# A change to a kernel

A Trainium2 kernel in Tile for eight cores. Each change is traced through the code before it is run; then its result is given, and at the end why.

## The inputs

From the reference program:

~~~python
D_MODEL = 2048
BATCH = 1
SEQ = 256
DEPTH = 2
N_MIXERS = 2
N_S5 = (DEPTH + 1) // 2
N_CONV = DEPTH // 2
S5_GROUP = 16
S5_GROUPS = D_MODEL // S5_GROUP
S5_STATE = 64
S5_CHUNK = 128
DT_MIN = 1e-3
DT_MAX = 1e-1
CONV_WIDTH = 31
D_FF = ((8 * D_MODEL + 3 * 256 - 1) // (3 * 256)) * 256
ALPHA = (2 * DEPTH) ** 0.25
BETA = (8 * DEPTH) ** -0.25
LN_EPS = 1e-5
N_MOD = 6
kernel_name = 'hybrid_s5_conformer_conv_deepnorm_adaln'
_drawn_inputs = setup_float32
def setup_float32(seed: int = 0) -> dict:
    key = jax.random.key(0)
    ks = jax.random.split(key, 24)
    f32 = jnp.float32
    D, G, P, I, F, W = D_MODEL, S5_GROUPS, S5_STATE, S5_GROUP, D_FF, CONV_WIDTH
    nrm = lambda k, shape, s: jax.random.normal(k, shape, f32) * s
    n_idx = jnp.arange(P, dtype=f32)
    return {
        'x': nrm(ks[0], (BATCH, SEQ, D), 1.0),
        'c': nrm(ks[1], (BATCH, D), 1.0),
        'ada_w': nrm(ks[2], (DEPTH, D, N_MOD * D), 0.1 * D ** -0.5),
        'ada_b': nrm(ks[3], (DEPTH, N_MOD * D), 0.01),
        'ln_g': 1.0 + nrm(ks[4], (DEPTH, 2, D), 0.01),
        'ln_b': nrm(ks[5], (DEPTH, 2, D), 0.01),
        's5_lam_re': -0.5 + nrm(ks[6], (N_S5, G, P), 0.01),
        's5_lam_im': math.pi * n_idx + nrm(ks[7], (N_S5, G, P), 0.01),
        's5_log_dt': jax.random.uniform(ks[8], (N_S5, G), f32, math.log(DT_MIN), math.log(DT_MAX)),
        's5_b_re': nrm(ks[9], (N_S5, G, P, I), (2 * I) ** -0.5),
        's5_b_im': nrm(ks[10], (N_S5, G, P, I), (2 * I) ** -0.5),
        's5_c_re': nrm(ks[11], (N_S5, G, I, P), (2 * P) ** -0.5),
        's5_c_im': nrm(ks[12], (N_S5, G, I, P), (2 * P) ** -0.5),
        's5_d': nrm(ks[13], (N_S5, D), 1.0),
        's5_w_glu': nrm(ks[14], (N_S5, D, 2 * D), BETA * D ** -0.5),
        'cv_w_pw1': nrm(ks[15], (N_CONV, D, 2 * D), D ** -0.5),
        'cv_w_dw': nrm(ks[16], (N_CONV, W, D), W ** -0.5),
        'cv_b_dw': nrm(ks[17], (N_CONV, D), 0.01),
        'cv_norm_g': 1.0 + nrm(ks[18], (N_CONV, D), 0.01),
        'cv_norm_b': nrm(ks[19], (N_CONV, D), 0.01),
        'cv_w_pw2': nrm(ks[20], (N_CONV, D, D), BETA * D ** -0.5),
        'ffn_w_gu': nrm(ks[21], (DEPTH, D, 2 * F), D ** -0.5),
        'ffn_w_down': nrm(ks[22], (DEPTH, F, D), BETA * F ** -0.5),
    }
def setup_float32(seed=0):
    import zlib
    import numpy as np
    out = dict(_drawn_inputs(seed))
    spreads = {}
    factors = {'ada_b': 6.92,
     'ln_g': 2.769,
     'ln_b': 2.701,
     's5_lam_re': 64.0,
     's5_lam_im': 64.0,
     's5_log_dt': 64.0,
     's5_b_re': 64.0,
     's5_b_im': 64.0,
     's5_c_re': 64.0,
     's5_c_im': 64.0,
     'cv_b_dw': 8.0,
     'cv_norm_g': 64.0,
     'cv_norm_b': 64.0}
    for name, (base, spread) in spreads.items():
        noise = np.random.default_rng([zlib.crc32(name.encode()), seed]).standard_normal(out[name].shape)
        drawn = base * np.exp(spread * noise) if base else spread * noise
        out[name] = __import__('jax').numpy.asarray(drawn.astype(out[name].dtype))
    for name, factor in factors.items():
        out[name] = (out[name] * factor).astype(out[name].dtype)
    return out
def setup_inputs():
    return {k: jnp.asarray(v).astype(jnp.bfloat16) for k, v in setup_float32(0).items()}
~~~

## The kernel

This version passes the check below. Parts that the changes do not touch are left out, as marked.

~~~python
import math
from concourse import bass, mybir
BF = mybir.dt.bfloat16
F32 = mybir.dt.float32
I32 = mybir.dt.int32
I16 = mybir.dt.int16
ALU = mybir.AluOpType
ACTF = mybir.ActivationFunctionType
AX = mybir.AxisListType
GROUPS = [list(range(8))]
CORES = ("core_a", "core_b", "hbm")
D = 2048
# ... lines 13 to 15 left out
W = 31
ALPHA = 4 ** 0.25
EPS = 1e-5
# ... lines 19 to 36 left out
def kernel(tc, ins, outs):
    from contextlib import ExitStack
    with ExitStack() as es:
        _kernel(tc, ins, outs, es)
def _kernel(tc, ins, outs, es):
    nc = tc.nc
    V, S, G, PE, SP = nc.vector, nc.scalar, nc.gpsimd, nc.tensor, nc.sync
    sync_dep = mybir.DependencyInfo(mybir.DependencyClass.Sync, mybir.DependencyReason.DATA)
    cpool = es.enter_context(tc.sbuf_pool(name="const", bufs=1))
    spool = es.enter_context(tc.sbuf_pool(name="scr", bufs=1))
    wpool = es.enter_context(tc.sbuf_pool(name="wts", bufs=1))
    psum = es.enter_context(tc.psum_pool(name="ps", bufs=1))
    def ct(shape, dt, name):
        return cpool.tile(shape, dt, name=name, tag=name)
    def st(shape, dt, tag, bufs=2):
        return spool.tile(shape, dt, name=tag, tag=tag, bufs=bufs)
    def mmps(shape=(128, 512), dt=F32):
        return psum.tile(list(shape), dt, name="mm", tag="mm", bufs=6)
    def auxps(shape=(128, 512), dt=F32):
        return psum.tile(list(shape), dt, name="aux", tag="aux", bufs=2)
    pid = SP.partition_id()
    identf = ct([128, 128], F32, "identf")
    G.memset(identf[:], 0.0)
    G.affine_select(out=identf[:], in_=identf[:], compare_op=ALU.not_equal, fill=1.0, base=0, pattern=[[-1, 128]], channel_multiplier=1)
    ident = ct([128, 128], BF, "ident")
    V.tensor_copy(ident[:], identf[:])
    NK = 41
    kvi = ct([128, NK], F32, "kvi")
    G.iota(kvi[:, 0:9], [[1, 9]], base=0, channel_multiplier=0, allow_small_or_imprecise_dtypes=True)
    G.iota(kvi[:, 9:41], [[8, 32]], base=0, channel_multiplier=0, allow_small_or_imprecise_dtypes=True)
    vrow = ct([128, 128], BF, "vrow")
# ... lines 68 to 85 stand in the diff
    lamrow = ct([8, 2, 128], BF, "lamrow")
    S.dma_start(out=lamrow[:, 0, :], in_=ins["s5_lam_re"][0].rearrange("(a e) p -> a (e p)", e=2))
    S.dma_start(out=lamrow[:, 1, :], in_=ins["s5_lam_im"][0].rearrange("(a e) p -> a (e p)", e=2))
    dtrow = ct([8, 2], BF, "dtrow")
    S.dma_start(out=dtrow[:], in_=ins["s5_log_dt"][0].rearrange("(a e) -> a e", e=2))
    braw = ct([128, 2, 8, 16], BF, "braw")
    S.dma_start(out=braw[:, 0], in_=ins["s5_b_re"][0].rearrange("(a e) p i -> (e p) a i", e=2))
    S.dma_start(out=braw[:, 1], in_=ins["s5_b_im"][0].rearrange("(a e) p i -> (e p) a i", e=2))
    craw = ct([128, 2, 2, 2, 64], BF, "craw")
    for ri, nm in enumerate(("s5_c_re", "s5_c_im")):
        src = ins[nm][0].rearrange("(h g) o p -> (g o) h p", h=2)
        S.dma_start(out=craw[:, ri, :, 0, :], in_=src)
    xtok = ct([128, 2, 256], BF, "xtok")
    S.dma_start(out=xtok[:], in_=ins["x"][0].rearrange("(b p) n -> p b n", p=128))
    OFF = {}
    o = 24
    for nm, n in (("s5_d", 2), ("ln_g", 8), ("ln_b", 8), ("cv_b_dw", 2), ("cv_w_dw", 62), ("cv_norm_g", 2), ("cv_norm_b", 2)):
        OFF[nm] = o
        o += n
    def load_vrow():
        own = bass.ds(pid * 256, 256)
        SP.dma_start(out=vrow[0:24, :], in_=ins["ada_b"].rearrange("l (m n) -> (l m) n", m=6)[:, own].rearrange("a (j n) -> a j n", n=128))
        G.dma_start(out=vrow[24:26, :], in_=ins["s5_d"].rearrange("l (j n) -> (l j) n", n=128))
        for nm in ("ln_g", "ln_b"):
            SP.dma_start(out=vrow[OFF[nm] : OFF[nm] + 8, :], in_=ins[nm].rearrange("l t n -> (l t) n")[:, own].rearrange("a (j n) -> a j n", n=128))
# ... lines 111 to 118 stand in the diff
        for q in range(2):
            t = slot()[:, 0:2048].rearrange("p (k n) -> p k n", k=8)
            for e in range(2):
                wload(t[:, 4 * e : 4 * e + 4], src[:, 8 * q + 4 * e : 8 * q + 4 * e + 4, :])
            ts.append(t)
        return lambda k, c: ts[k // 8][:, k % 8, 128 * c : 128 * c + 128]
    def load_ada(l, m):
        return load_mat(ins["ada_w"][l, :, bass.ds(pid * 256 + m * 2048, 256)])
    def load_cols(w, off):
        return load_mat(w[:, bass.ds(pid * 256 + off, 256)])
    def load_gu(l):
        ts = []
        for q in range(8):
            t = slot()[:, 0:2816].rearrange("p (k n) -> p k n", k=2)
            for gv in range(2):
                src = ins["ffn_w_gu"][l, 256 * q : 256 * q + 256, bass.ds(pid * FL + gv * FF, FL)]
                wload(t[:, :, gv * FL : gv * FL + FL], src.rearrange("(k p) n -> p k n", p=128))
            ts.append(t)
        return ts
    def load_down(l):
        ts = []
        for q in range(4):
            t = slot()
            w = ins["ffn_w_down"][l, :, 512 * q : 512 * q + 512]
            for a, b in ((0, 3), (3, 5)):
                wload(t[:, 512 * a : 512 * b].rearrange("p (k n) -> p k n", k=b - a), w[64 + 128 * a : 64 + 128 * b].rearrange("(k p) n -> p k n", p=128))
            wload(t[64:128, 2560:3072], w[0:64, :])
            ts.append(t)
        return ts
    w_sc = load_ada(0, 1)
    load_vrow()
    nrow = ct([32, 128], BF, "nrow")
    for i, nm in enumerate(("cv_norm_g", "cv_norm_b")):
        G.dma_start(out=nrow[16 * i : 16 * i + 16, :], in_=ins[nm][0].rearrange("(k n) -> k n", n=128))
    w_sh = load_ada(0, 0)
    w_gt = load_ada(0, 2)
    ps = auxps()
    PE.matmul(ps[:, 0:16], lhsT=crow[:], rhs=ident[0:16, 0:16], start=True, stop=True)
    cth = ct([128, 16], F32, "cth")
    S.activation(cth[:], ps[:, 0:16], ACTF.Tanh, scale=0.5)
    ch = ct([128, 16], F32, "ch")
    V.tensor_scalar(out=ch[:], in0=ps[:, 0:16], scalar1=0.5, scalar2=None, op0=ALU.mult)
    cact = ct([128, 16], BF, "cact")
    V.scalar_tensor_tensor(out=cact[:], in0=cth[:], scalar=1.0, in1=ch[:], op0=ALU.add, op1=ALU.mult)
    ldt = ct([8, 2, 64], BF, "ldt")
    V.tensor_copy(ldt[:], dtrow[:].unsqueeze(2).broadcast_to([8, 2, 64]))
    ps = auxps()
    PE.matmul(ps[:, 0:8], lhsT=lamrow[:, 0, :], rhs=ident[0:8, 0:8], start=True, stop=True)
    PE.matmul(ps[:, 8:16], lhsT=lamrow[:, 1, :], rhs=ident[0:8, 0:8], start=True, stop=True)
    PE.matmul(ps[:, 16:24], lhsT=ldt[:].rearrange("a e p -> a (e p)"), rhs=ident[0:8, 0:8], start=True, stop=True)
# ... lines 169 to 171 left out
    S.activation(dt[:], ps[:, 16:24], ACTF.Exp)
    lrt = ct([128, 2, 8], F32, "lrt")
    V.tensor_tensor(out=lrt[:], in0=lam[:], in1=dt[:].unsqueeze(1).broadcast_to([128, 2, 8]), op=ALU.mult)
# ... lines 175 to 178 left out
    CW2 = 2 * math.pi - CW1
    PI_ = 3.1415925
    def tables_a(a, b):
# ... lines 182 to 184 left out
        V.tensor_tensor(out=angr[:, k], in0=lrt[:, 0, :].unsqueeze(1).broadcast_to(sh_), in1=kb, op=ALU.mult)
        S.activation(Emag[:, k], angr[:, k], ACTF.Exp)
        V.tensor_tensor(out=ang[:, k], in0=lrt[:, 1, :].unsqueeze(1).broadcast_to(sh_), in1=kb, op=ALU.mult)
        V.tensor_scalar(out=nr[:, k], in0=ang[:, k], scalar1=1.0 / (2 * math.pi), scalar2=MAGIC, op0=ALU.mult, op1=ALU.add)
        V.tensor_scalar(out=nr[:, k], in0=nr[:, k], scalar1=MAGIC, scalar2=None, op0=ALU.subtract)
        V.scalar_tensor_tensor(out=ang[:, k], in0=nr[:, k], scalar=-CW1, in1=ang[:, k], op0=ALU.mult, op1=ALU.add)
        V.scalar_tensor_tensor(out=ang[:, k], in0=nr[:, k], scalar=-CW2, in1=ang[:, k], op0=ALU.mult, op1=ALU.add)
        V.tensor_scalar(out=ang[:, k], in0=ang[:, k], scalar1=PI_, scalar2=-PI_, op0=ALU.min, op1=ALU.max)
    def tables_b(a, b):
        k = slice(a, b)
        S.activation(sn[:, k], ang[:, k], ACTF.Sin)
        S.activation(cs[:, k], ang[:, k], ACTF.Sin, scale=0.5)
        S.activation(cs[:, k], cs[:, k], ACTF.Square)
        V.tensor_scalar(out=cs[:, k], in0=cs[:, k], scalar1=-2.0, scalar2=1.0, op0=ALU.mult, op1=ALU.add)
# ... lines 199 to 201 left out
    V.tensor_tensor(out=pw[:, 0], in0=Emag[:, 0:9, :], in1=cs[:, 0:9, :], op=ALU.mult)
    V.tensor_tensor(out=pw[:, 1], in0=Emag[:, 0:9, :], in1=sn[:, 0:9, :], op=ALU.mult)
    pwx = st([128, 2, 9, 8, 16], BF, "gz1", 1)
    S.copy(pwx[:, 0], pw[:, 0].unsqueeze(3).broadcast_to([128, 9, 8, 16]))
    G.tensor_copy(pwx[:, 1], pw[:, 1].unsqueeze(3).broadcast_to([128, 9, 8, 16]))
    den = ct([128, 2, 8], F32, "den")
    V.tensor_tensor(out=den[:], in0=lam[:], in1=lam[:], op=ALU.mult)
    rden = ct([128, 8], F32, "rden")
    V.tensor_tensor(out=rden[:], in0=den[:, 0], in1=den[:, 1], op=ALU.add)
    V.reciprocal(rden[:], rden[:])
    rl = ct([128, 2, 8], F32, "rl")
    V.tensor_tensor(out=rl[:], in0=lam[:], in1=rden[:].unsqueeze(1).broadcast_to([128, 2, 8]), op=ALU.mult)
    am1 = ct([128, 8], F32, "am1")
    V.tensor_scalar(out=am1[:], in0=pw[:, 0, 1, :], scalar1=1.0, scalar2=None, op0=ALU.subtract)
# ... lines 216 to 218 left out
    V.tensor_tensor(out=cf[:, 0], in0=am1[:], in1=rl[:, 0], op=ALU.mult)
    V.tensor_tensor(out=tcf[:, 0], in0=ai1, in1=rl[:, 1], op=ALU.mult)
    V.tensor_tensor(out=cf[:, 1], in0=ai1, in1=rl[:, 0], op=ALU.mult)
    V.tensor_tensor(out=tcf[:, 1], in0=am1[:], in1=rl[:, 1], op=ALU.mult)
    V.tensor_tensor(out=cf[:, 0], in0=cf[:, 0], in1=tcf[:, 0], op=ALU.add)
    V.tensor_tensor(out=cf[:, 1], in0=cf[:, 1], in1=tcf[:, 1], op=ALU.subtract)
# ... lines 225 to 229 left out
    V.tensor_tensor(out=tB[0][:], in0=braw[:, 0], in1=cr_, op=ALU.mult)
    V.tensor_tensor(out=tB[1][:], in0=braw[:, 1], in1=ci_, op=ALU.mult)
    V.tensor_tensor(out=tB[2][:], in0=braw[:, 1], in1=cr_, op=ALU.mult)
    V.tensor_tensor(out=tB[3][:], in0=braw[:, 0], in1=ci_, op=ALU.mult)
    V.tensor_tensor(out=Bb[:, 0], in0=tB[0][:], in1=tB[1][:], op=ALU.subtract)
    V.tensor_tensor(out=Bb[:, 1], in0=tB[2][:], in1=tB[3][:], op=ALU.add)
    sZ = [128, 8, 8, 16]
    def pbc(ri, k0):
# ... lines 238 to 251 stand in the diff
    ps = auxps((128, 2, 2, 128), BF)
    for ri in range(2):
        for h in range(2):
            PE.transpose(ps[:, ri, h, :], craw[:, ri, h].rearrange("p d q -> p (d q)"), ident[:])
    for ri in range(2):
        for e in range(2):
            pp = slice(64 * e, 64 * e + 64)
            src = ps[pp, ri].rearrange("p h (a e o) -> p (h a) e o", a=4, e=2)[:, :, e, :]
            V.tensor_copy(Cc[pp, ri], src)
            V.tensor_scalar(out=Cp[pp, ri, :, e], in0=src, scalar1=1.0 - 2.0 * ri, scalar2=None, op0=ALU.mult)
    ps = auxps()
    PE.matmul(ps[:, 0:128], lhsT=vrow[:], rhs=ident[:], start=True, stop=True)
    vec = ct([128, 128], F32, "vec")
    S.copy(vec[:], ps[:, 0:128])
    ps = auxps()
    PE.matmul(ps[:, 0:32], lhsT=nrow[:], rhs=ident[0:32, 0:32], start=True, stop=True)
    cvn = ct([128, 2, 16], F32, "cvn")
    V.tensor_copy(cvn[:], ps[:, 0:32].rearrange("p (a k) -> p a k", a=2))
    def vcol(nm, idx=0):
        return vec[:, OFF[nm] + 2 * idx : OFF[nm] + 2 * idx + 2]
    mods = [ct([128, 6, 2], F32, f"mod{l}") for l in range(2)]
    def gemv(l, m, w):
        ps = auxps()
        for j in range(2):
            for k in range(16):
                PE.matmul(ps[:, j : j + 1], lhsT=w(k, j), rhs=cact[:, k : k + 1], start=(k == 0), stop=(k == 15))
        V.tensor_tensor(out=mods[l][:, m, :], in0=ps[:, 0:2], in1=vec[:, 12 * l + 2 * m : 12 * l + 2 * m + 2], op=ALU.add)
        return mods[l][:, m, :]
    def plus1(t, name, scale=1.0):
        r = ct([128, 2], F32, name)
        V.tensor_scalar(out=r[:], in0=t, scalar1=1.0, scalar2=scale, op0=ALU.add, op1=ALU.mult)
        return r
    def gb(l, which, sc1, sh, name):
        g = ct([128, 2], F32, name + "g")
        b = ct([128, 2], F32, name + "b")
        V.tensor_tensor(out=g[:], in0=vcol("ln_g", 2 * l + which), in1=sc1[:], op=ALU.mult)
        V.tensor_tensor(out=b[:], in0=vcol("ln_b", 2 * l + which), in1=sc1[:], op=ALU.mult)
        V.tensor_tensor(out=b[:], in0=b[:], in1=sh, op=ALU.add)
        return g, b
    H = 128
    FM = 264
# ... lines 293 to 304 stand in the diff
        sq = st([128, 2, H], F32, "sq")
        S.activation(sq[:], z, ACTF.Square)
        return sq
    def stats_mm(z, sq, dst):
# ... lines 309 to 335 stand in the diff
        dg = st([128, 2, H], F32, "dg")
        V.tensor_scalar(out=dg[:, 0, :], in0=identf[:], scalar1=y[:], scalar2=None, op0=ALU.mult)
        V.tensor_scalar(out=dg[:, 1, :], in0=identf[:], scalar1=nm[:], scalar2=None, op0=ALU.mult)
        ps = auxps()
        PE.matmul(ps[:, 0:256], lhsT=onesf[:], rhs=dg[:].rearrange("p a t -> p (a t)"), start=True, stop=True)
        ab = st([128, 2, H], dt_, "ab" if dt_ == F32 else "abb", 2)
        S.copy(ab[:], ps[:, 0:256].rearrange("p (a t) -> p a t", a=2))
        return ab
    def new_msg(gp, bp, hf):
        msg = st([128, FM], I16, "msg")
        if hf == 0:
            m = msg[:, 0:260].bitcast(BF).rearrange("p (j n) -> p j n", j=2)
            V.tensor_copy(m[:, :, 128], gp[:])
            V.tensor_copy(m[:, :, 129], bp[:])
        else:
            V.memset(msg[:, 0:260].rearrange("p (j n) -> p j n", j=2)[:, :, 128:130], 0)
        return msg
    def fill_msg(msg, z, gp):
        for j in range(2):
            V.tensor_scalar(out=msg[:, 130 * j : 130 * j + 128].bitcast(BF), in0=z[:, j, :], scalar1=gp[:, j : j + 1], scalar2=None, op0=ALU.mult)
    def mstat(t):
        return t[..., 260:264].bitcast(F32)
    def zk(zall, hf, k):
        r, j = divmod(k, 2)
        n = 130 if hf == 0 else 128
        return zall[:, r, 130 * j : 130 * j + n].bitcast(BF)
    def ztiles():
        return [st([128, 8, FM], I16, f"gz{h}", 1) for h in range(2)]
    def ytiles():
        return [st([128, 8, 256], BF, f"gy{h}", 1) for h in range(2)]
# ... lines 366 to 368 left out
        V.tensor_scalar(out=g[:], in0=vcol("ln_g", 2 * l + which), scalar1=ALPHA, scalar2=None, op0=ALU.mult)
        V.tensor_scalar(out=b[:], in0=vcol("ln_b", 2 * l + which), scalar1=ALPHA, scalar2=None, op0=ALU.mult)
        return g, b
    def ln_own(z, ab, g, b):
        sh_ = [128, 2, H]
        t = st(sh_, F32, "lnt")
        ax = st(sh_, F32, "ax")
        V.tensor_tensor(out=t[:], in0=z[:], in1=ab[:, 0, :].unsqueeze(1).broadcast_to(sh_), op=ALU.mult)
        V.tensor_tensor(out=t[:], in0=t[:], in1=ab[:, 1, :].unsqueeze(1).broadcast_to(sh_), op=ALU.add)
        for j in range(2):
            S.activation(ax[:, j, :], t[:, j, :], ACTF.Identity, scale=g[:, j : j + 1], bias=b[:, j : j + 1])
        return ax
    def fold2(ps, ab, ex):
        sh_ = [128, 2, H]
        t = st(sh_, F32, "ft", 3)
        V.tensor_tensor(out=t[:], in0=ps[:, :, 0:128], in1=ab[:, 0, :].unsqueeze(1).broadcast_to(sh_), op=ALU.mult)
        for q in range(2):
            V.scalar_tensor_tensor(out=t[:, q, :], in0=ab[:, 1, :], scalar=ex[:, q, 0:1], in1=t[:, q, :], op0=ALU.mult, op1=ALU.add)
        return t
    def exb(l, n):
# ... lines 389 to 406 stand in the diff
            def gu_tile(i):
                p = pair_ps()
                if i < 5:
                    for gv in range(2):
                        c0 = gv * (FL + 64) + 128 * i
                        for k in range(16):
                            PE.matmul(p[:, gv, 0:n], lhsT=gu[k // 2][:, k % 2, c0 : c0 + 128], rhs=zk(zall[hf], hf, k), start=(k == 0), stop=(k == 15))
                else:
                    for k in range(16):
                        PE.matmul(p[:, 0, 0:n], lhsT=gu[k // 2][:, k % 2, 640:768], rhs=zk(zall[hf], hf, k), start=(k == 0), stop=(k == 15))
                return p
            def epi(i, p):
                if hf == 0:
                    if i < 5:
                        V.tensor_copy(ex[:, i], p[:, :, 128:130])
                    else:
                        V.tensor_copy(ex[:, 5, 0], p[:, 0, 128:130])
                if i < 5:
                    t = fold2(p, ab, ex[:, i])
                    S.activation(sg[0:64, i], t[64:128, 0, :], ACTF.Silu, bias=ex[64:128, i, 0, 1:2])
                    S.activation(sg[64:128, (i - 1) % 6], t[0:64, 0, :], ACTF.Silu, bias=ex[0:64, i, 0, 1:2])
                    tvs[i] = t[:, 1, :]
                    if i == 0:
                        V.scalar_tensor_tensor(out=hid[64:128, 5, :], in0=tvs[5][64:128], scalar=ex[64:128, 5, 0, 1:2], in1=sg[64:128, 5], op0=ALU.add, op1=ALU.mult)
                    for c in [i - 1] * (i > 0) + [4] * (i == 4):
                        V.scalar_tensor_tensor(out=hid[:, c, :], in0=tvs[c], scalar=ex[:, c, 1, 1:2], in1=sg[:, c], op0=ALU.add, op1=ALU.mult)
                else:
                    t = st([128, H], F32, "ftm")
                    V.tensor_tensor(out=t[:], in0=p[:, 0, 0:128], in1=ab[:, 0, :], op=ALU.mult)
                    V.scalar_tensor_tensor(out=t[:], in0=ab[:, 1, :], scalar=ex[:, 5, 0, 0:1], in1=t[:], op0=ALU.mult, op1=ALU.add)
# ... lines 437 to 471 stand in the diff
            PE.matmul(p[:, 0:256], lhsT=ident[:], rhs=pin[:, r, :], start=(r == 0), stop=(r == 7))
        z = st([128, 2, H], F32, "z", 3)
        for j in range(2):
            V.scalar_tensor_tensor(out=z[:, j, :], in0=p[:, 128 * j : 128 * j + 128], scalar=gtf1[:, j : j + 1], in1=ax[:, j, :], op0=ALU.mult, op1=ALU.add)
        return z
    sc = gemv(0, 1, w_sc)
    sc1 = plus1(sc, "sc1_0")
    sh = gemv(0, 0, w_sh)
    ps = auxps((128, 2, 256), BF)
    for j in range(2):
        for tb in range(2):
            PE.transpose(ps[:, j, 128 * tb : 128 * tb + 128], xtok[:, tb, 128 * j : 128 * j + 128], ident[:])
    xT = ct([128, 2, 256], BF, "xT")
    S.copy(xT[:], ps[:])
    u32 = ct([128, 2, 256], F32, "u32")
    ub = ct([128, 2, 256], BF, "ub")
    for j in range(2):
        S.activation(u32[:, j, :], xT[:, j, :], ACTF.Identity, scale=sc1[:, j : j + 1], bias=sh[:, j : j + 1])
        V.tensor_scalar(out=ub[:, j, :], in0=xT[:, j, :], scalar1=sc1[:, j : j + 1], scalar2=sh[:, j : j + 1], op0=ALU.mult, op1=ALU.add)
    ax0 = ct([128, 2, 256], F32, "ax0")
    S.mul(ax0[:], xT[:], ALPHA)
    cmul(Zp, 0, Bb)
# ... lines 494 to 499 left out
    for h in range(2):
        wt = st([128, 2, 8, 128], BF, "pout", 2)
        for ri in range(2):
            ps = mmps((128, 8, 128), BF)
            for k in range(8):
                PE.transpose(ps[:, k, :], Zp[:, ri, k, 4 * h : 4 * h + 4].rearrange("p a e i -> p (a e i)"), ident[:])
            if ri == 0:
                V.tensor_copy(wt[:, ri], ps[:])
            else:
                S.copy(wt[:, ri], ps[:])
        WinT.append(wt)
    ubv = ub[:].rearrange("p j (c s) -> p j c s", s=T8)
    sps = [mmps((128, 2, 2, NC_)) for _ in range(4)]
    for h in range(2):
        for ri in range(2):
            for s in range(T8):
                for g4 in range(4):
                    pp = slice(32 * g4, 32 * g4 + 32)
                    PE.matmul(sps[g4][:, h, ri, :], lhsT=WinT[h][pp, ri, T8 - 1 - s, :], rhs=ubv[pp, h, :, s], start=(s == 0), stop=(s == T8 - 1))
    Ssb = st([128, 2, 8, NC_], F32, "Ssb", 1)
    for g4 in range(4):
        dst = Ssb[:].rearrange("p r (h g) c -> p g h r c", g=4)[:, g4]
        if g4 % 2 == 0:
            V.tensor_copy(dst, sps[g4][:])
        else:
            S.copy(dst, sps[g4][:])
    psM = auxps()
    psMv = psM[:].rearrange("p (h k o) -> p h k o", h=2, k=8)
    for gp in range(8):
        h, g4 = divmod(gp, 4)
        for k in range(8):
            for ri in range(2):
                PE.matmul(
                    psMv[32 * g4 : 32 * g4 + 32, h, k, :],
                    lhsT=Zp[:, ri, k, gp].rearrange("p e i -> p (e i)"),
                    rhs=Cp[:, ri, gp].rearrange("p e o -> p (e o)"),
                    start=(ri == 0), stop=(ri == 1),
# ... lines 537 to 541 left out
    V.tensor_tensor(out=r1[:], in0=Ssb[:, 0], in1=cosT, op=ALU.mult)
    G.tensor_tensor(out=r2[:], in0=Ssb[:, 1], in1=sinT, op=ALU.mult)
    V.tensor_tensor(out=r3[:], in0=Ssb[:, 1], in1=cosT, op=ALU.mult)
    G.tensor_tensor(out=r4[:], in0=Ssb[:, 0], in1=sinT, op=ALU.mult)
    V.tensor_tensor(out=r1[:], in0=r1[:], in1=r2[:], op=ALU.add)
    V.tensor_tensor(out=r3[:], in0=r3[:], in1=r4[:], op=ALU.subtract)
    Gs = st([128, 2, 8, NC_], F32, "Gs", 1)
    fl = lambda t: t.rearrange("p a c -> p (a c)")
    V.tensor_tensor_scan(out=fl(Gs[:, 0]), data0=fl(rho[:]), data1=fl(r1[:]), initial=0.0, op0=ALU.mult, op1=ALU.add)
    V.tensor_tensor_scan(out=fl(Gs[:, 1]), data0=fl(rho[:]), data1=fl(r3[:]), initial=0.0, op0=ALU.mult, op1=ALU.add)
    q1, q2, q3, q4 = (st(sR, F32, "rr", 4) for i in range(4))
    V.tensor_tensor(out=q1[:], in0=Gs[:, 0], in1=cosT, op=ALU.mult)
    G.tensor_tensor(out=q4[:], in0=Gs[:, 0], in1=sinT, op=ALU.mult)
    V.tensor_tensor(out=q2[:], in0=Gs[:, 1], in1=sinT, op=ALU.mult)
    G.tensor_tensor(out=q3[:], in0=Gs[:, 1], in1=cosT, op=ALU.mult)
    Hb = ct([128, 2, 8, NC_], BF, "Hb")
    V.tensor_tensor(out=Hb[:, 0], in0=q1[:], in1=q2[:], op=ALU.subtract)
    V.scalar_tensor_tensor(out=Hb[:, 1], in0=q3[:], scalar=-1.0, in1=q4[:], op0=ALU.mult, op1=ALU.subtract)
    Mbd = st([128, 2, 8, 128], BF, "gz0", 1)
    G.memset(Mbd[:], 0.0)
    G.memset(ZC[:, 1], 0.0)
    for g4 in range(4):
# ... lines 564 to 570 stand in the diff
    glu_v = load_cols(ins["s5_w_glu"][0], 0)
    glu_g = load_cols(ins["s5_w_glu"][0], 2048)
    w_shf = load_ada(0, 3)
    yt = ytiles()
    X = Exchange(yt)
    ysend = ct([128, 2, 256], BF, "ysend")
    for h in range(2):
        py = mmps()
        pyv = py[:, 0:256].rearrange("p (c s) -> p c s", s=T8)
        for k in range(T8):
            PE.matmul(pyv[:, :, k:T8], lhsT=Mbd[:, h, k, :], rhs=ubv[:, h, :, 0 : T8 - k], start=(k == 0), stop=False, skip_group_check=True)
        for j in range(T8):
            for ri in range(2):
                for g4 in range(4):
                    gp = 4 * h + g4
                    PE.matmul(
                        pyv[32 * g4 : 32 * g4 + 32, 1:NC_, j],
                        lhsT=CW[:, ri, j, gp].rearrange("p e o -> p (e o)"),
                        rhs=Hb[:, ri, gp, 0 : NC_ - 1],
                        start=False, stop=(j == T8 - 1 and ri == 1), skip_group_check=True,
                    )
        y = st([128, 256], F32, "ft", 3)
        V.scalar_tensor_tensor(out=y[:], in0=u32[:, h, :], scalar=vcol("s5_d")[:, h : h + 1], in1=py[:, 0:256], op0=ALU.mult, op1=ALU.add)
        S.activation(ysend[:, h, :], y[:], ACTF.Gelu_apprx_tanh)
        X.send(h, ysend[:, h, :])
    X.close()
    sh = gemv(0, 3, w_shf)
    g1, b1 = gb(0, 0, plus1(sc, "sc1_0f"), sh, "gb0f")
    glu = [[pair_ps(128) for j in range(2)] for hf in range(2)]
    def glu_mm(hf, j, jj, first, last):
        for q, w in enumerate((glu_v, glu_g)):
            for r in range(8):
                PE.matmul(glu[hf][j][:, q, :], lhsT=w(2 * r + jj, j), rhs=yt[jj][:, r, 128 * hf : 128 * hf + 128], start=(first and r == 0 and q == 0), stop=(last and r == 7), skip_group_check=True)
    zall = ztiles()
    zs, msgs, sqs = [], [], []
    def glu_epi(hf):
        z = st([128, 2, H], F32, "z", 3)
        for j in range(2):
            p = glu[hf][j]
            th = st([128, H], F32, "th")
            S.activation(th[:], p[:, 1, :], ACTF.Tanh, scale=0.5)
            V.scalar_tensor_tensor(out=th[:], in0=th[:], scalar=1.0, in1=p[:, 0, :], op0=ALU.add, op1=ALU.mult)
            V.scalar_tensor_tensor(out=z[:, j, :], in0=th[:], scalar=hg[:, j : j + 1], in1=ax0[:, j, 128 * hf : 128 * hf + 128], op0=ALU.mult, op1=ALU.add)
        zs.append(z)
    def pre_send(hf, z, gp, bp):
        sq = square_of(z[:])
        msg = new_msg(gp, bp, hf)
        fill_msg(msg, z, gp)
        stats_mm(z[:], sq, mstat(msg[:]))
        return msg
    for hf in range(2):
        for j in range(2):
            glu_mm(hf, j, 0, True, False)
    X = Exchange(zall)
    glu_mm(0, 0, 1, False, True)
    glu_mm(0, 1, 1, False, True)
# ... lines 627 to 698 stand in the diff
    axs = []
    for hf in range(2):
        cv = st([128, 2, H], F32, "cv")
        cmsg = new_msg(None, None, 1)
        pc = mmps()
        for j in range(2):
            for t in range(W):
                PE.matmul(pc[:, 128 * j : 128 * j + 128], lhsT=diag[:, j, t, :], rhs=vpad[:, j, 128 * hf + t : 128 * hf + t + 128], start=(t == 0), stop=(t == W - 1))
        for j in range(2):
            S.activation(cv[:, j, :], pc[:, 128 * j : 128 * j + 128], ACTF.Identity, bias=vcol("cv_b_dw")[:, j : j + 1])
# ... lines 709 to 731 stand in the diff
        s4 = [128, 8, 2, H]
        a4 = act.rearrange("p (r j) n -> p r j n", j=2)
        for c in range(4):
            rr = slice(2 * c, 2 * c + 2)
            s4 = [128, 2, 2, H]
            V.tensor_tensor(out=a4[:, rr], in0=src[:, rr, :, 0:128], in1=ab[:, 0, :].unsqueeze(1).unsqueeze(1).broadcast_to(s4), op=ALU.mult)
# ... lines 738 to 767 stand in the diff
        msg = st([128, FM], I16, "msg")
        V.memset(msg[:, 256:260], 0)
        ps = auxps((128, 256), BF)
        for j in range(2):
# ... lines 772 to 781 stand in the diff
            S.activation(ot[:, rr], fin[hf][:, rr, 0:256].bitcast(BF), ACTF.Identity, scale=y[:], bias=nm[:])
            gv = lambda i: gbo[:, i, 1024 * c : 1024 * c + 1024].rearrange("p (r n) -> p r n", n=256)
            V.tensor_tensor(out=ot[:, rr], in0=ot[:, rr], in1=gv(0), op=ALU.mult)
            V.tensor_tensor(out=ot[:, rr], in0=ot[:, rr], in1=gv(1), op=ALU.add)
            SP.dma_start(out=outs[0][0, 128 * hf : 128 * hf + 128, 1024 * c : 1024 * c + 1024].rearrange("p (r n) -> p r n", n=256), in_=ot[:, rr])
~~~

## The check

Each version is built for the chip and then run in the instruction-level simulator with its race detector on. The run must end, and the outputs must be finite and agree with the reference within bounds. A version can fail by a data race, a semaphore race, a deadlock, NaN or inf, wrong values, a read of memory that it has not written, or a refusal by the build. The simulator fills memory that was never written with NaN and refuses most reads of bytes that still belong to an earlier tile. Tile gives a tile its slot at its first write; tiles of one tag take their slots in the order in which the code first writes them, while other ready work may be reordered; a deadlock over slots is found when the kernel is built.

## Change 1, to the kernel above

~~~diff
--- before.py
+++ after.py
@@ -68,18 +68,25 @@
     V.memset(vrow[:], 0.0)
     onesf = ct([128, 128], F32, "onesf")
     V.memset(onesf[:], 1.0)
+    invd = ct([128, 1], F32, "invd")
+    V.memset(invd[:], 1.0 / D)
     ZC = st([128, 2, 2, 8, 8, 2, 16], BF, "big16", 1)
     G.memset(ZC[:, 0], 0.0)
     Zp, CW = ZC[:, 0], ZC[:, 1]
     Cp = ct([128, 2, 8, 2, 16], BF, "Cp")
     V.memset(Cp[:], 0.0)
     hist = []
-    DEPTH = 4
+    AHEAD = 700 * 1024
     def wload(out, in_):
         d = SP.dma_start(out=out, in_=in_)
-        if len(hist) >= DEPTH:
-            tc.add_manual_dep(d.ins, hist[-DEPTH].ins.name, sync_dep, reason="dma queue depth")
-        hist.append(d)
+        size = 2 * math.prod(out.shape)
+        ahead = 0
+        for prev, n in reversed(hist):
+            if ahead >= AHEAD:
+                tc.add_manual_dep(d.ins, prev.ins.name, sync_dep, reason="dma queue depth")
+                break
+            ahead += n
+        hist.append((d, size))
         return d
     crow = ct([16, 128], BF, "crow")
     S.dma_start(out=crow[:], in_=ins["c"][0].rearrange("(k p) -> k p", p=128))
@@ -111,8 +118,13 @@
         G.dma_start(out=vrow[OFF["cv_b_dw"] : OFF["cv_b_dw"] + 2, :], in_=ins["cv_b_dw"].rearrange("l (j n) -> (l j) n", n=128))
         G.dma_start(out=vrow[OFF["cv_w_dw"] : OFF["cv_w_dw"] + 62, :], in_=ins["cv_w_dw"].rearrange("l t (j n) -> (l t j) n", n=128))
     SLOTS = 16
-    def slot(p=128):
-        return wpool.tile([128, 3072], BF, name="w", tag="w", bufs=SLOTS)
+    nslot = [0]
+    def slot():
+        t = wpool.tile([128, 3072], BF, name="w", tag="w", bufs=SLOTS)
+        if nslot[0] < SLOTS:
+            V.memset(t[0:64, 2560:3072], 0.0)
+        nslot[0] += 1
+        return t
     def load_mat(src):
         ts = []
         src = src.rearrange("(k p) n -> p k n", p=128)
@@ -238,14 +250,15 @@
         return pwx[:, ri, k0 : k0 + 8]
     def xbc(t):
         return t.unsqueeze(1).broadcast_to(sZ)
-    def cmul(dst, pk, x, ris=(0, 1)):
-        for ri in ris:
+    def cmul(dst, pk, x, engs=(V, V)):
+        for ri in range(2):
+            E = engs[ri]
             two = st([128, 2, 8, 8, 16], BF, f"gy{ri}", 1)
-            V.tensor_tensor(out=two[:, 0], in0=pbc(0, pk), in1=xbc(x[:, ri]), op=ALU.mult)
-            V.tensor_tensor(out=two[:, 1], in0=pbc(1, pk), in1=xbc(x[:, 1 - ri]), op=ALU.mult)
+            E.tensor_tensor(out=two[:, 0], in0=pbc(0, pk), in1=xbc(x[:, ri]), op=ALU.mult)
+            E.tensor_tensor(out=two[:, 1], in0=pbc(1, pk), in1=xbc(x[:, 1 - ri]), op=ALU.mult)
             for e in range(2):
                 pp = slice(64 * e, 64 * e + 64)
-                V.tensor_tensor(out=dst[pp, ri, :, :, e].rearrange("p k a i -> p (k a) i"), in0=two[pp, 0].rearrange("p k a i -> p (k a) i"), in1=two[pp, 1].rearrange("p k a i -> p (k a) i"), op=ALU.subtract if ri == 0 else ALU.add)
+                E.tensor_tensor(out=dst[pp, ri, :, :, e].rearrange("p k a i -> p (k a) i"), in0=two[pp, 0].rearrange("p k a i -> p (k a) i"), in1=two[pp, 1].rearrange("p k a i -> p (k a) i"), op=ALU.subtract if ri == 0 else ALU.add)
     Cc = ct([128, 2, 8, 16], BF, "Cc")
     for ri in range(2):
         V.tensor_copy(craw[:, ri, :, 1, :], craw[:, ri, :, 0, :])
@@ -293,12 +306,17 @@
     class Exchange:
         def __init__(self, tiles):
             self.t = tiles
+            self.inc = {}
             self.cm = tc.collective(replica_groups=GROUPS, shared_outs=[t[:] for t in tiles], sems=len(tiles))
             self.cc = self.cm.__enter__()
-        def send(self, i, in_, pattern="R p f -> S p R f"):
+        def trigger(self, i, in_, pattern="R p f -> S p R f"):
             kw = {"repeat": pattern} if pattern.startswith("R p f") else {"rearrange": pattern}
-            inc = self.cc.remote_dma_broadcast_einops(self.t[i][:], in_, remote_sem=self.cc.sems[i], **kw)
-            self.cc.wait_inc(self.cc.sems[i], inc, acquire=[self.t[i][:]])
+            self.inc[i] = self.cc.remote_dma_broadcast_einops(self.t[i][:], in_, remote_sem=self.cc.sems[i], **kw)
+        def wait(self, i):
+            self.cc.wait_inc(self.cc.sems[i], self.inc[i], acquire=[self.t[i][:]])
+        def send(self, i, in_):
+            self.trigger(i, in_)
+            self.wait(i)
         def close(self):
             self.cm.__exit__(None, None, None)
     def square_of(z):
@@ -309,27 +327,17 @@
         ps = auxps()
         for q, t in enumerate((z, sq[:])):
             for j in range(2):
-                PE.matmul(ps[:, q : q + 1], lhsT=t[:, j, :], rhs=onesf[:, 0:1], start=(j == 0), stop=(j == 1))
+                PE.matmul(ps[:, q : q + 1], lhsT=t[:, j, :], rhs=invd[:], start=(j == 0), stop=(j == 1))
         V.tensor_copy(dst, ps[:, 0:2])
     def token_stats(all_f32):
-        s = st([128, 2], F32, "ssum")
-        V.tensor_reduce(out=s[:], in_=all_f32.rearrange("p r f -> p f r"), axis=AX.X, op=ALU.add)
         mq = st([128, 2], F32, "smq")
-        V.tensor_scalar(out=mq[:], in0=s[:], scalar1=1.0 / D, scalar2=None, op0=ALU.mult)
+        V.tensor_reduce(out=mq[:], in_=all_f32.rearrange("p r f -> p f r"), axis=AX.X, op=ALU.add)
         w = st([128, 1], F32, "nw")
-        hw = st([128, 1], F32, "nhw")
         y = st([128, 1], F32, "ny")
-        t = st([128, 1], F32, "nt")
         nm = st([128, 1], F32, "snm")
         V.scalar_tensor_tensor(out=w[:], in0=mq[:, 0:1], scalar=mq[:, 0:1], in1=mq[:, 1:2], op0=ALU.mult, op1=ALU.subtract)
         V.tensor_scalar(out=w[:], in0=w[:], scalar1=-1.0, scalar2=0.0, op0=ALU.mult, op1=ALU.max)
-        V.tensor_scalar(out=w[:], in0=w[:], scalar1=EPS, scalar2=None, op0=ALU.add)
-        V.tensor_scalar(out=t[:].bitcast(I32), in0=w[:].bitcast(I32), scalar1=1, scalar2=None, op0=ALU.arith_shift_right)
-        V.tensor_scalar(out=hw[:], in0=w[:], scalar1=-0.5, scalar2=None, op0=ALU.mult)
-        V.tensor_scalar(out=y[:].bitcast(I32), in0=t[:].bitcast(I32), scalar1=-1.0, scalar2=1597463007.0, op0=ALU.mult, op1=ALU.add)
-        for _ in range(3):
-            V.scalar_tensor_tensor(out=t[:], in0=y[:], scalar=hw[:], in1=y[:], op0=ALU.mult, op1=ALU.mult)
-            V.scalar_tensor_tensor(out=y[:], in0=t[:], scalar=1.5, in1=y[:], op0=ALU.add, op1=ALU.mult)
+        G.tensor_scalar(out=y[:], in0=w[:], scalar1=EPS, scalar2=-0.5, op0=ALU.add, op1=ALU.pow)
         V.scalar_tensor_tensor(out=nm[:], in0=mq[:, 0:1], scalar=-1.0, in1=y[:], op0=ALU.mult, op1=ALU.mult)
         return y, nm
     def spread(y, nm, dt_=F32):
@@ -389,18 +397,17 @@
         return ct([128, n, 2, 2], F32, l)
     def pair_ps(w=130):
         return mmps()[:, 0 : 2 * w].rearrange("p (q n) -> p q n", q=2)
-    def ffn(l, zall, z_in, gtf1, gl, fill, fill2):
+    def ffn(l, zall, sts, z_in, fill, out_stage):
         gu = load_gu(l)
         dn = load_down(l)
         ga, ba = alpha_gb(l, 0, f"f{l}")
         ex = exb(f"fex{l}", 6)
         abs_, hids = [], []
-        pin = ytiles()
-        X = Exchange(pin)
         for hf in range(2):
             n = 130 if hf == 0 else 128
             hid = st([128, 6, H], BF, "hid", 2)
             hids.append(hid)
+            G.memset(hid[0:64, 5, :], 0.0)
             sg = st([128, 6, H], BF, "sg", 2)
             tvs = {}
             ab = None
@@ -437,35 +444,44 @@
                     S.activation(sg[64:128, 4], t[0:64], ACTF.Silu, bias=ex[0:64, 5, 0, 1:2])
                     tvs[5] = t
             p0 = gu_tile(5)
-            y, nm = token_stats(mstat(zall[hf]))
             p1 = gu_tile(0)
-            ab = spread(y, nm)
+            ab = spread(*sts[hf])
             abs_.append(ab)
             epi(5, p0)
             epi(0, p1)
             for i in range(1, 5):
                 epi(i, gu_tile(i))
         axs = [ln_own(z_in[hf], abs_[hf], ga, ba) for hf in range(2)]
-        for f in fill:
-            f()
-        for hf in range(2):
+        pin, out = ytiles(), ztiles()
+        X = Exchange(pin + out)
+        def down(hf):
             pout = st([128, 8, 2, H], BF, "pout", 2)
             for q in range(4):
                 p = mmps()
                 for a in range(4):
                     for k in range(6):
-                        lo = 0 if k < 5 else 64
-                        PE.matmul(p[:, 128 * a : 128 * a + 128], lhsT=dn[q][lo:128, 512 * k + 128 * a : 512 * k + 128 * a + 128], rhs=hids[hf][lo:128, k, :], start=(k == 0), stop=(k == 5))
+                        PE.matmul(p[:, 128 * a : 128 * a + 128], lhsT=dn[q][:, 512 * k + 128 * a : 512 * k + 128 * a + 128], rhs=hids[hf][:, k, :], start=(k == 0), stop=(k == 5))
                 dst = pout[:, 2 * q : 2 * q + 2].rearrange("p r j t -> p (r j t)")
                 if q % 2 == 0:
                     V.tensor_copy(dst, p[:])
                 else:
                     S.copy(dst, p[:])
-            X.send(hf, pout[:].rearrange("p r j t -> p r (j t)"), "R p S f -> S p R f")
+            X.trigger(hf, pout[:].rearrange("p r j t -> p r (j t)"), "R p S f -> S p R f")
+        for f in fill:
+            f()
+        down(0)
+        down(1)
+        X.wait(0)
+        zs = [out_stage(0, X, out, pin[0], axs[0])]
+        X.wait(1)
+        zs.append(out_stage(1, X, out, pin[1], axs[1]))
+        X.wait(2)
+        s0 = token_stats(mstat(out[0]))
+        X.trigger(3, zs[1][1][:])
+        X.wait(3)
         X.close()
-        for f in fill2:
-            f()
-        return pin, axs
+        s1 = token_stats(mstat(out[1]))
+        return out, [s0, s1], [z[0] for z in zs]
     def collect(pin, ax, gtf1):
         p = mmps()
         for r in range(8):
@@ -564,7 +580,7 @@
         pp = slice(32 * g4, 32 * g4 + 32)
         S.copy(Mbd[pp, :, :, 32 * g4 : 32 * g4 + 32].rearrange("p h k o -> p (h k) o"),
                psMv[pp].rearrange("p h k o -> p (h k) o"))
-    cmul(CW, 1, Cc)
+    cmul(CW, 1, Cc, (V, G))
     gt = gemv(0, 2, w_gt)
     hg = plus1(gt, "hg0", 0.5)
     sc = gemv(0, 4, load_ada(0, 4))
@@ -627,72 +643,74 @@
     glu_epi(0)
     glu_mm(1, 0, 1, False, True)
     msg = pre_send(0, zs[0], g1, b1)
-    X.send(0, msg[:])
+    X.trigger(0, msg[:])
     glu_mm(1, 1, 1, False, True)
     glu_epi(1)
     gtf = gemv(0, 5, load_ada(0, 5))
     gt1 = plus1(gtf, "gt1_0f")
     msg = pre_send(1, zs[1], g1, b1)
+    X.wait(0)
+    sts = [token_stats(mstat(zall[0]))]
     X.send(1, msg[:])
     X.close()
+    sts.append(token_stats(mstat(zall[1])))
     env = {}
     def mod_filler(l, m, name):
         def f():
             env[name] = gemv(l, m, load_ada(l, m))
         return f
-    pin, axs = ffn(0, zall, zs, gt1, None, [mod_filler(1, 1, "sc"), mod_filler(1, 0, "sh")], [])
-    g1, b1 = gb(0, 1, plus1(env["sc"], "sc1_1"), env["sh"], "gb1m")
     diag = st([128, 2, W, 128], BF, "big16", 1)
     for j in range(2):
         for t in range(W):
             col = OFF["cv_w_dw"] + 2 * t + j
-            V.tensor_scalar(out=diag[:, j, t, :], in0=ident[:], scalar1=vec[:, col : col + 1], scalar2=None, op0=ALU.mult)
+            G.tensor_scalar(out=diag[:, j, t, :], in0=ident[:], scalar1=vec[:, col : col + 1], scalar2=None, op0=ALU.mult)
     vpad = ct([128, 2, W - 1 + SEQ], BF, "vpad")
-    V.memset(vpad[:], 0.0)
-    def exchange_z(pin, axs, gt1, g1, b1, filler):
-        zall = ztiles()
-        X = Exchange(zall)
-        zs = []
-        for hf in range(2):
-            z = collect(pin[hf], axs[hf], gt1)
-            zs.append(z)
-            msg = pre_send(hf, z, g1, b1)
-            X.send(hf, msg[:])
-            filler(hf)
-        X.close()
-        return zall, zs
-    gt_w = {}
-    def fill_l1(hf):
+    G.memset(vpad[:], 0.0)
+    def out0(hf, X, out, pin, ax):
+        g1, b1 = env["gb"]
+        z = collect(pin, ax, gt1)
+        msg = pre_send(hf, z, g1, b1)
         if hf == 0:
-            gt_w["gt"] = gemv(1, 2, load_ada(1, 2))
-        else:
-            gt_w["scf"] = gemv(1, 4, load_ada(1, 4))
+            X.trigger(2, msg[:])
+        return z, msg
+    def fill0():
+        sc = gemv(1, 1, load_ada(1, 1))
+        sh = gemv(1, 0, load_ada(1, 0))
+        env["gb"] = gb(0, 1, plus1(sc, "sc1_1"), sh, "gb1m")
+    zall, sts, zs = ffn(0, zall, sts, zs, [fill0], out0)
+    gt = gemv(1, 2, load_ada(1, 2))
+    scf = gemv(1, 4, load_ada(1, 4))
     pw1 = [load_cols(ins["cv_w_pw1"][0], 0), load_cols(ins["cv_w_pw1"][0], 2048)]
-    zall, zs = exchange_z(pin, axs, gt1, g1, b1, fill_l1)
-    gt1 = plus1(gt_w["gt"], "gt1_1")
+    gt1 = plus1(gt, "gt1_1")
     ex = exb("pex", 2)
     hb = ct([128, 2], F32, "hb")
     abs_ = []
-    for hf in range(2):
+    def pw1_mm(hf, j):
         n = 130 if hf == 0 else 128
-        ab = None
-        for j in range(2):
-            p = pair_ps()
-            for q in range(2):
-                for k in range(16):
-                    PE.matmul(p[:, q, 0:n], lhsT=pw1[q](k, j), rhs=zk(zall[hf], hf, k), start=(k == 0), stop=(k == 15))
-            if ab is None:
-                ab = spread(*token_stats(mstat(zall[hf])))
-                abs_.append(ab)
-            if hf == 0:
-                V.tensor_copy(ex[:, j], p[:, :, 128:130])
-                V.tensor_scalar(out=hb[:, j : j + 1], in0=ex[:, j, 1, 1:2], scalar1=0.5, scalar2=None, op0=ALU.mult)
-            t = fold2(p, ab, ex[:, j])
-            th = st([128, H], F32, "th")
-            S.activation(th[:], t[:, 1, :], ACTF.Tanh, scale=0.5, bias=hb[:, j : j + 1])
-            V.tensor_scalar(out=th[:], in0=th[:], scalar1=0.5, scalar2=0.5, op0=ALU.mult, op1=ALU.add)
-            o = W - 1 + 128 * hf
-            V.scalar_tensor_tensor(out=vpad[:, j, o : o + 128], in0=t[:, 0, :], scalar=ex[:, j, 0, 1:2], in1=th[:], op0=ALU.add, op1=ALU.mult)
+        p = pair_ps()
+        for q in range(2):
+            for k in range(16):
+                PE.matmul(p[:, q, 0:n], lhsT=pw1[q](k, j), rhs=zk(zall[hf], hf, k), start=(k == 0), stop=(k == 15))
+        return p
+    def pw1_epi(hf, j, p):
+        ab = abs_[hf]
+        if hf == 0:
+            V.tensor_copy(ex[:, j], p[:, :, 128:130])
+            V.tensor_scalar(out=hb[:, j : j + 1], in0=ex[:, j, 1, 1:2], scalar1=0.5, scalar2=None, op0=ALU.mult)
+        t = fold2(p, ab, ex[:, j])
+        th = st([128, H], F32, "th")
+        S.activation(th[:], t[:, 1, :], ACTF.Tanh, scale=0.5, bias=hb[:, j : j + 1])
+        V.tensor_scalar(out=th[:], in0=th[:], scalar1=0.5, scalar2=0.5, op0=ALU.mult, op1=ALU.add)
+        o = W - 1 + 128 * hf
+        V.scalar_tensor_tensor(out=vpad[:, j, o : o + 128], in0=t[:, 0, :], scalar=ex[:, j, 0, 1:2], in1=th[:], op0=ALU.add, op1=ALU.mult)
+    pp0 = pw1_mm(0, 0)
+    abs_.append(spread(*sts[0]))
+    pw1_epi(0, 0, pp0)
+    pw1_epi(0, 1, pw1_mm(0, 1))
+    pp0 = pw1_mm(1, 0)
+    abs_.append(spread(*sts[1]))
+    pw1_epi(1, 0, pp0)
+    pw1_epi(1, 1, pw1_mm(1, 1))
     xa = alpha_gb(0, 1, "x2")
     ct_ = [st([128, 8, FM], I16, f"gz{h}", 1) for h in range(2)]
     X = Exchange(ct_)
@@ -709,23 +727,26 @@
         sq = square_of(cv[:])
         V.tensor_copy(cmsg[:, 0:260].bitcast(BF).rearrange("p (j n) -> p j n", j=2)[:, :, 0:128], cv[:])
         stats_mm(cv[:], sq, mstat(cmsg[:]))
-        X.send(hf, cmsg[:])
+        if hf == 1:
+            X.wait(0)
+            sts = [token_stats(mstat(ct_[0]))]
+        X.trigger(hf, cmsg[:])
         axs.append(ln_own(zs[hf], abs_[hf], *xa))
+    X.wait(1)
     X.close()
+    sts.append(token_stats(mstat(ct_[1])))
     w_shf = load_ada(1, 3)
     pw2 = load_mat(ins["cv_w_pw2"][0])
     shf = gemv(1, 3, w_shf)
     w_gtf = load_ada(1, 5)
-    g1, b1 = gb(1, 0, plus1(gt_w["scf"], "sc1_1f"), shf, "gb1f")
-    zall = None
+    g1, b1 = gb(1, 0, plus1(scf, "sc1_1f"), shf, "gb1f")
     cvt = ytiles()
     zs = []
     pz = []
     for hf in range(2):
-        y, nm = token_stats(mstat(ct_[hf]))
+        ab = spread(*sts[hf], BF)
         if hf == 0:
             gtf = gemv(1, 5, w_gtf)
-        ab = spread(y, nm, BF)
         sh_ = [128, 16, H]
         src = ct_[hf][:, :, 0:260].bitcast(BF).rearrange("p r (j n) -> p r j n", j=2)
         act = cvt[hf][:].rearrange("p r (j n) -> p (r j) n", j=2)
@@ -738,30 +759,32 @@
             V.tensor_tensor(out=a4[:, rr], in0=a4[:, rr], in1=ab[:, 1, :].unsqueeze(1).unsqueeze(1).broadcast_to(s4), op=ALU.add)
             for k in range(4 * c, 4 * c + 4):
                 S.activation(act[:, k, :], act[:, k, :], ACTF.Silu, scale=cvn[:, 0, k : k + 1], bias=cvn[:, 1, k : k + 1])
-        p = mmps()
-        for j in range(2):
-            for k in range(16):
-                PE.matmul(p[:, 128 * j : 128 * j + 128], lhsT=pw2(k, j), rhs=act[:, k, :], start=(k == 0 and j == 0), stop=(k == 15), skip_group_check=True)
+        p = [mmps(), mmps()]
+        for k in range(16):
+            for j in range(2):
+                PE.matmul(p[j][:, 0:128], lhsT=pw2(k, j), rhs=act[:, k, :], start=(k == 0), stop=(k == 15))
         pz.append(p)
     zall = ztiles()
     X = Exchange(zall)
     for hf in range(2):
         z = st([128, 2, H], F32, "z", 3)
         for j in range(2):
-            V.scalar_tensor_tensor(out=z[:, j, :], in0=pz[hf][:, 128 * j : 128 * j + 128], scalar=gt1[:, j : j + 1], in1=axs[hf][:, j, :], op0=ALU.mult, op1=ALU.add)
+            V.scalar_tensor_tensor(out=z[:, j, :], in0=pz[hf][j][:, 0:128], scalar=gt1[:, j : j + 1], in1=axs[hf][:, j, :], op0=ALU.mult, op1=ALU.add)
         zs.append(z)
         msg = pre_send(hf, z, g1, b1)
-        X.send(hf, msg[:])
+        if hf == 1:
+            X.wait(0)
+            sts = [token_stats(mstat(zall[0]))]
+        X.trigger(hf, msg[:])
+    X.wait(1)
     X.close()
+    sts.append(token_stats(mstat(zall[1])))
     gt1 = plus1(gtf, "gt1_1f")
-    pin, axs = ffn(1, zall, zs, gt1, None, [], [])
-    fin = [st([128, 8, FM], I16, f"gz{h}", 1) for h in range(2)]
-    X = Exchange(fin)
     gbo = st([128, 2, 2048], BF, "big16", 1)
     for i, nm_ in enumerate(("ln_g", "ln_b")):
         S.dma_start(out=gbo[:, i, :], in_=ins[nm_][1, 1:2, :].broadcast_to([128, 2048]))
-    for hf in range(2):
-        z = collect(pin[hf], axs[hf], gt1)
+    def out1(hf, X, out, pin, ax):
+        z = collect(pin, ax, gt1)
         sq = square_of(z[:])
         zb = st([128, 2, H], BF, "zb")
         V.tensor_copy(zb[:], z[:])
@@ -772,10 +795,12 @@
             PE.transpose(ps[:, 128 * j : 128 * j + 128], zb[:, j, :], ident[:])
         V.tensor_copy(msg[:, 0:256].bitcast(BF), ps[:])
         stats_mm(z[:], sq, mstat(msg[:]))
-        X.send(hf, msg[:])
-    X.close()
+        if hf == 0:
+            X.trigger(2, msg[:])
+        return z, msg
+    fin, sts, zs = ffn(1, zall, sts, zs, [], out1)
     for hf in range(2):
-        y, nm = token_stats(mstat(fin[hf]))
+        y, nm = sts[hf]
         ot = st([128, 8, 256], BF, "pout", 2)
         for c in range(2):
             rr = slice(4 * c, 4 * c + 4)
~~~

### Trace

1. Hunks in order.
 - `invd` (constant 1/2048) is added, and `wload` changes from a depth of 4 to a byte budget.
 - `slot()` gains `V.memset(t[0:64, 2560:3072], 0.0)` for the first 16 tiles of tag "w".
 - `cmul` takes engines.
 - `Exchange` splits into trigger and wait.
 - `stats_mm` uses `invd`. `token_stats` uses a GpSimd `pow`.
 - `ffn` takes ready statistics, zeroes `hid[0:64, 5, :]`, runs `down` on all 128 partitions, and uses one four-tile exchange (tags gy0, gy1, gz0, gz1).
 - `cmul(CW, 1, Cc, (V, G))` is called.
 - `diag` and `vpad` move to GpSimd, ahead of the FFN.
 - pw1 is split into `pw1_mm` and `pw1_epi`.
 - The convolution and pw2 exchanges wait separately, and pw2 uses two PSUM tiles.
 - The final output stage moves into the second `ffn`.

2. `wload`: can the dependency point forward or at itself? The loop walks `reversed(hist)` before `hist.append((d, size))`, so `prev` is always an earlier DMA. A load_mat piece is [128, 4, 256], 262144 bytes. Against 716800 bytes, three pieces reach 786432, and the fourth-last becomes the dependency. Every edge goes backwards on SP, so no cycle arises here.

3. `slot()` numbering. Each `load_mat` takes two tiles: w_sc 0-1, w_sh 2-3, w_gt 4-5, `load_ada(0, 4)` 6-7, glu_v 8-9, glu_g 10-11, w_shf 12-13, `load_ada(0, 5)` 14-15. All sixteen memsets are then spent. In the first `ffn`, `load_gu` takes tiles 16-23 and `load_down` tiles 24-27, with `nslot[0]` at 16 or more, so `if nslot[0] < SLOTS` is false for all of them.

4. What does a `load_down` tile contain? For (0,3) the DMA writes columns 0:1536 of all partitions. For (3,5) it writes columns 1536:2560. Then `wload(t[64:128, 2560:3072], w[0:64, :])` writes only the upper 64 partitions. Partitions 0:64 of columns 2560:3072 get no write under tiles 24-27.

5. Who reads that hole? Formerly `lo = 0 if k < 5 else 64` kept k = 5 on partitions 64:128. Now the operand is `dn[q][:, 512 * k + 128 * a : ...]`. For q = 0, a = 0, k = 0 it reads columns 0:128, written. For k = 4 it reads 2048:2176, written. For k = 5 it reads 2560:2688 on partitions 0:127, and the lower half was not written by this tile. For a = 3 it reads 2944:3072, again with an unwritten lower half.

6. Do the old memsets cover it? They were made through tiles 0-15, which are different tiles with their own lifetimes. Tile 24 inherits the physical slot of an earlier one, for instance an ada or glu tile, whose zeros at 2560:3072 remain. So the bytes are not NaN. With `G.memset(hid[0:64, 5, :], 0.0)` the product is numerically zero even over a slot that held a `gu` tile, whose loads reach column 2816 with finite weights. The values would be right, but the check states that most reads of bytes still belonging to an earlier tile are refused. Nothing between the `slot()` call and the matmul rewrites those bytes under the new tile. This read is such a read, on every schedule, at the first `down(0)`, k = 5.

7. Remaining places: statistics. `rhs=invd[:]` is [128,1] fp32, written before use; the sums over cores become means, matching the removed `1.0 / D`. `w` is max(var, 0), and `(w + EPS)^-0.5` is the same inverse root. `G.tensor_scalar` has SBUF operands only. The Trainium skill does not say whether GpSimd takes `pow`; nothing printed refuses it.

8. Held tiles: do the moved `token_stats` calls exceed two buffers of "ny" and "snm"? GLU makes two, read by `spread` in `ffn` before s0 and s1 are made. s0 and s1 are read by the pw1 spreads before the convolution's `sts[0]`. The pairs never overlap three deep. "z" has three buffers; `axs = [ln_own(...)]` reads both old z tiles before `out_stage` needs new ones. "msg" has two, and `zs[1][1]` is the second of the pair. No slot cycle shows.

9. Exchange order: `down(0)` and `down(1)` trigger sems 0 and 1, wait 0 precedes `out_stage(0)`, which triggers 2; then wait 1, `out_stage(1)`, wait 2, trigger 3, wait 3. Every wait has its trigger earlier, and each tile has its own sem. `ztiles()` for `out` is taken after all `gu_tile` reads of `zall`, and `fill0` sets `env["gb"]` before `out0` reads it.

10. tag "big16": ZC, then `diag`, then `gbo`. CW is last read by the py matmuls before `diag` is written, and `diag` is last read in the convolution before the `gbo` DMA. GpSimd in `cmul` reads pwx and Cc from SBUF, so its ban on PSUM is not touched. `pwx` shares tag gz1 with `zall[1]`, first written much later.

11. pw2: `p = [mmps(), mmps()]` per half gives four live "mm" tiles of six. In a shared bank, as the Trainium skill's PSUM page puts it, a second group's start would clear the first group's written bits; separate tiles keep the interleaved groups apart. That closes.

12. Weighing: the only certain fault is the read of `dn[q][0:64, 2560:3072]` in tiles 24-27, beyond the one-time memsets of the first sixteen tiles. Arithmetic would stay finite and correct, so the refusal depends on the tile-ownership check stated for the simulator. The forecast is a refused read of another tile's leftover data in the first FFN's down projection; the remaining chance is that the leftover zeros and weights are let through, in which case nothing else found stops it.

Verdict before the run: it reads memory that it has not written, or goes out of bounds (chance of passing: 30 in 100).

### Result

The version was refused by the build.

~~~text
AssertionError: tensor_scalar on nc.gpsimd: op0=add and op1=pow must each be one of bypass, add, subtract, mult, max, min, is_equal, is_gt, is_ge, is_le, is_lt, the Pool engine's TENSOR_SCALAR op set (neuron-cc: NCC_IXCG966 "Instruction engine check failed (Pool)"; a bit-vector op pair is a Vector-engine-only form there, NCC_IBIR766). not_equal and the bit-vector ops run on nc.vector.tensor_scalar; divide, pow, mod and abs_max on neither engine's tensor_scalar
~~~

## Trying a fix

The build stops at a `tensor_scalar` on `nc.gpsimd` with `op0=add` and `op1=pow`. Only one printed line has that pair: `G.tensor_scalar(out=y[:], in0=w[:], scalar1=EPS, scalar2=-0.5, op0=ALU.add, op1=ALU.pow)` in `token_stats`, which the change put in place of the Newton iteration. The message's list for the Pool engine has add but not pow, and it refuses pow on the Vector form too, so moving the line to `V` would not help. Step 7 let it through. A repair has to supply (w + EPS)^-0.5 from accepted operations; the shift, seed and three Newton steps of the passing version do so without another activation table. The other printed `G.tensor_scalar`, for `diag`, uses mult, which is listed. The message says nothing of the hole in steps 4 to 6: `load_down` leaves partitions 0:64 of columns 2560:3072 unwritten, so each such tile is zeroed there too.

~~~diff
--- before.py
+++ after.py
@@ -156,4 +156,5 @@
                 wload(t[:, 512 * a : 512 * b].rearrange("p (k n) -> p k n", k=b - a), w[64 + 128 * a : 64 + 128 * b].rearrange("(k p) n -> p k n", p=128))
             wload(t[64:128, 2560:3072], w[0:64, :])
+            V.memset(t[0:64, 2560:3072], 0.0)
             ts.append(t)
         return ts
@@ -338,5 +339,13 @@
         V.scalar_tensor_tensor(out=w[:], in0=mq[:, 0:1], scalar=mq[:, 0:1], in1=mq[:, 1:2], op0=ALU.mult, op1=ALU.subtract)
         V.tensor_scalar(out=w[:], in0=w[:], scalar1=-1.0, scalar2=0.0, op0=ALU.mult, op1=ALU.max)
-        G.tensor_scalar(out=y[:], in0=w[:], scalar1=EPS, scalar2=-0.5, op0=ALU.add, op1=ALU.pow)
+        hw = st([128, 1], F32, "nhw")
+        t = st([128, 1], F32, "nt")
+        V.tensor_scalar(out=w[:], in0=w[:], scalar1=EPS, scalar2=None, op0=ALU.add)
+        V.tensor_scalar(out=t[:].bitcast(I32), in0=w[:].bitcast(I32), scalar1=1, scalar2=None, op0=ALU.arith_shift_right)
+        V.tensor_scalar(out=hw[:], in0=w[:], scalar1=-0.5, scalar2=None, op0=ALU.mult)
+        V.tensor_scalar(out=y[:].bitcast(I32), in0=t[:].bitcast(I32), scalar1=-1.0, scalar2=1597463007.0, op0=ALU.mult, op1=ALU.add)
+        for _ in range(3):
+            V.scalar_tensor_tensor(out=t[:], in0=y[:], scalar=hw[:], in1=y[:], op0=ALU.mult, op1=ALU.mult)
+            V.scalar_tensor_tensor(out=y[:], in0=t[:], scalar=1.5, in1=y[:], op0=ALU.add, op1=ALU.mult)
         V.scalar_tensor_tensor(out=nm[:], in0=mq[:, 0:1], scalar=-1.0, in1=y[:], op0=ALU.mult, op1=ALU.mult)
         return y, nm
~~~

The Newton lines passed the build in the kernel above, and `t` and `hw` are used only inside the call, so their two buffers suffice. The new memset comes after the loads of its tile, touches none of their bytes and waits only for accesses earlier in the program, so no slot cycle is seen. Risk remains in what the refusal hid: Pool arithmetic in `cmul` on partitions 64:128 and the four-tile exchange. Passing is the likelier outcome. Chance of passing: 68 in 100.

The patched version passed the check.

The run confirms that the build accepts the restored steps and that, with the hole in `load_down` filled, nothing else in the change fails the check; the patched version was not run on a chip. The patch cures the refusal. It gives up the one-instruction root on GpSimd. The memset in `load_down` was not tested alone, so its need is not proven. With it, the sixteen memsets in `slot()` serve no read, since those tiles all come from `load_mat`.

## Why change 1 failed

The builder checks both ops of a GpSimd `tensor_scalar` against a fixed list while the instruction is being built, so values, buffers and waits play no part. The rule comes from the message. Before the change these lines were safe because the root was built on the Vector engine from a shift, multiplications and additions, each in a form that the build accepts.

On a chip. The build refuses this version, so no program exists and nothing reaches a chip.

The trace in hindsight. Step 7 had the right line and let it go: it argued that "nothing printed refuses it", which took the absence of a rule as permission. What was printed should have kept the question open: the line is the only `pow` in the code printed before the run, and the earlier code built the root without it. The exact op list was not printed.

Step 6 names another suspect, the lower half of `t[:, 2560:3072]` in `load_down`, unwritten by tiles 24 to 27. The arithmetic of steps 3 to 5 holds on recount: eight `load_mat` calls use the sixteen memsets, and `load_gu` and `load_down` come after. The refusal it predicted was never put to the test, because the build stopped first and the patched version fills the hole. Step 12 ranked only that read and called it "the only certain fault", which no run bears out.

To carry over. When an elementwise step moves to GpSimd or takes a new ALU op, check that this engine's form of the instruction accepts each op. `pow` is refused in `tensor_scalar` on GpSimd and on the Vector engine alike.
